# A change to a kernel

A Trainium2 kernel in Tile. Each change is traced through the code before it is run; then its result is given, and at the end why.

## The inputs

From the reference program:

~~~python
D_MODEL = 1024
BATCH = 1
SEQ = 256
DEPTH = 2
EPS = 1e-6
HEAD_DIM = 64
ATTN_PATTERNS = ((128, 1), (512, 4), (2048, 16))
N_ATTN_GROUPS = 3
HEADS_PER_GROUP = 8
N_ATTN_HEADS = N_ATTN_GROUPS * HEADS_PER_GROUP
ATTN_WIDTH = N_ATTN_HEADS * HEAD_DIM
ATTN_OUT_WIDTH = HEADS_PER_GROUP * HEAD_DIM
ROPE_THETA = 10000.0
SSD_WIDTH = 2 * D_MODEL
SSD_HEAD_DIM = 64
SSD_HEADS = SSD_WIDTH // SSD_HEAD_DIM
SSD_GROUPS = 8
SSD_HEADS_PER_GROUP = SSD_HEADS // SSD_GROUPS
SSD_STATE = 128
SSD_CHUNK = 128
SSD_CONV = 4
SSD_XBC_WIDTH = SSD_WIDTH + 2 * SSD_GROUPS * SSD_STATE
LRU_BLOCKS = 16
LRU_BLOCK_WIDTH = 80
LRU_WIDTH = LRU_BLOCKS * LRU_BLOCK_WIDTH
LRU_CONV = 4
LRU_C = 8.0
N_BRANCHES = 3
IN_SPLITS = (ATTN_WIDTH, ATTN_WIDTH, ATTN_WIDTH, SSD_WIDTH, SSD_XBC_WIDTH, SSD_HEADS,
             LRU_WIDTH, LRU_WIDTH, N_BRANCHES * D_MODEL)
IN_COLS = sum(IN_SPLITS)
MOE_GROUPS = 4
EXPERTS_PER_GROUP = 8
N_EXPERTS = MOE_GROUPS * EXPERTS_PER_GROUP
TOP_K = 2
~~~

The reference program's inputs, by name, type and shape:

~~~text
x: float32 [1, 256, 1024]
c: float32 [1, 1024]
positions: int32 [1, 256]
ada_w: float32 [2, 1024, 6144]
ada_b: float32 [2, 6144]
norm1_g: float32 [2, 1024]
norm2_g: float32 [2, 1024]
w_in: float32 [2, 1024, 16416]
ssd_conv_w: float32 [2, 4, 4096]
ssd_conv_b: float32 [2, 4096]
ssd_dt_bias: float32 [2, 32]
ssd_a_log: float32 [2, 32]
ssd_d: float32 [2, 32]
ssd_norm_g: float32 [2, 2048]
lru_conv_w: float32 [2, 4, 1280]
lru_conv_b: float32 [2, 1280]
lru_w_r: float32 [2, 16, 80, 80]
lru_b_r: float32 [2, 1280]
lru_w_i: float32 [2, 16, 80, 80]
lru_b_i: float32 [2, 1280]
lru_lambda: float32 [2, 1280]
w_br_attn: float32 [2, 512, 1024]
w_br_ssd: float32 [2, 2048, 1024]
w_br_lru: float32 [2, 1280, 1024]
w_out: float32 [2, 1024, 1024]
router_wg: float32 [2, 1024, 4]
router_bg: float32 [2, 4]
router_we: float32 [2, 1024, 4, 8]
router_be: float32 [2, 4, 8]
exp_w_gate: float32 [2, 32, 1024, 512]
exp_w_up: float32 [2, 32, 1024, 512]
exp_w_down: float32 [2, 32, 512, 1024]
final_g: float32 [1024]
~~~

## The kernel

This version passes the check below. Parts that the changes do not touch are left out, as marked.

~~~python
import math
from collections import deque
from contextlib import ExitStack
import numpy as np
import concourse.bass as bass
import concourse.tile as tile
from concourse import mybir
F32 = mybir.dt.float32
F32R = mybir.dt.float32r
I32 = mybir.dt.int32
AF = mybir.ActivationFunctionType
OP = mybir.AluOpType
AX = mybir.AxisListType
DEPTH = 2
EPS = 1e-6
NEG = -1e30
CAP = 64
SSD_EVERY = 3
N_PAGES, N_HALF = 41, 10
DENSE, BRANCH, OUT, MOE, MOE_END = (4, 8), (99, 9), (99, 6), (99, 4), (99, 18)
Q0, K0, V0, Z0, X0, DT0, LG0, LX0, MG0 = 0, 1536, 3072, 4608, 6656, 10752, 10784, 12064, 13344
def _chunks():
    ch = []
    def put(kind, i, c0, n=512):
        ch.append((kind, i, [(c0, c0 + n)]))
    b0, c0 = X0 + 2048, X0 + 3072
    for s in range(2):
        put("B", s, b0 + 512 * s)
        put("C", s, c0 + 512 * s)
        put("X", 2 * s, X0 + 1024 * s)
        put("X", 2 * s + 1, X0 + 1024 * s + 512)
    for g in range(3):
        put("v", g, V0 + 512 * g)
    for hp in range(4):
        for kind, base in (("q", Q0), ("k", K0)):
            ch.append((kind, hp, [(base + (8 * g + 2 * hp + j) * 64 + 32 * e, base + (8 * g + 2 * hp + j) * 64 + 32 * e + 32)
                                  for e in range(2) for g in range(3) for j in range(2)]))
    for i in range(4):
        put("z", i, Z0 + 512 * i)
    for n in range(2):
        put("m", (n, 1), MG0 + 1024 + 512 * n)
    put("lx", 0, LX0)
    put("lx", 1, LX0 + 512)
    ch.append(("lxg", 0, [(LX0 + 1024, LX0 + 1280), (LG0, LG0 + 256)]))
    put("lg", 0, LG0 + 256)
    put("lg", 1, LG0 + 768)
    for b in (0, 2):
        for n in range(2):
            put("m", (n, b), MG0 + 1024 * b + 512 * n)
    return ch
CHUNKS = _chunks()
CHUNK_W = [sum(hi - lo for lo, hi in pieces) for _, _, pieces in CHUNKS]
CHUNK_AT = [1024 * sum(CHUNK_W[:i]) for i in range(len(CHUNKS) + 1)]
def _straddles(i):
    return 0 < i < 10 and (128 * i) % 80 != 0
LRU_B = [0]
for _i in range(10):
    LRU_B.append(LRU_B[-1] + (4 if _straddles(_i) else 2))
_COLS = {}
# ... lines 60 to 65 left out
NCOL = _nc
_CONST = {}
# ... lines 68 to 70 left out
    def put(name, a):
        off = sum(p.shape[1] for p in parts)
        _CONST[name] = (off, off + a.shape[1])
        parts.append(np.ascontiguousarray(a, dtype=np.float32))
    le = (i[:, None] <= i[None, :]).astype(np.float32)
# ... lines 76 to 97 left out
CONSTS = _consts()
def bc(ap, shape):
    return ap.to_broadcast(shape)
class Pages:
    def __init__(self, pool, n):
        self.pool, self.n, self.live, self.on_free = pool, n, 0, None
        self.peak = 0
    def get(self, shape, dtype, name):
        assert self.live < self.n, name
        self.live += 1
        self.peak = max(self.peak, self.live)
        return self.pool.tile(shape, dtype, name=name, tag="page")
    def free(self, n=1):
        self.live -= n
        if self.on_free:
            self.on_free()
class Ring:
    def __init__(self, nc, pages, loads):
        self.nc, self.pages, self.loads = nc, pages, deque(loads)
        self.ready = deque()
        self.reserve = 0
        self.ahead = 8
        pages.on_free = self.pump
        self.on = False
    def start(self):
        self.on = True
        self.pump()
    def pump(self):
        while self.on and self.loads and len(self.ready) < self.ahead and self.pages.live < self.pages.n - self.reserve:
            self.issue()
    def issue(self):
        shape, src = self.loads.popleft()
        t = self.pages.get(shape, F32, "w")
        self.nc.sync.dma_start(t, src)
        self.ready.append(t)
    def take(self):
        if not self.ready:
            self.issue()
        t = self.ready.popleft()
        self.pump()
        return t
class Side:
    def __init__(self):
        self.clock, self.threads = 0, []
    def add(self, gen):
        self.threads.append([self.clock, gen])
    def tick(self, most=3):
        self.clock += 1
        n = 0
        for t in list(self.threads):
            if n >= most:
                break
            if t[0] <= self.clock:
                n += 1
                try:
                    t[0] = self.clock + next(t[1])
                except StopIteration:
                    self.threads.remove(t)
    def drain(self, keep=0):
        while len(self.threads) > keep:
            self.tick(99)
def trunk(tc, a, out, dbg=None):
    nc = tc.nc
    ctx = ExitStack()
    with ctx:
        cpool = ctx.enter_context(tc.tile_pool(name="const", bufs=1))
        small = ctx.enter_context(tc.tile_pool(name="small", bufs=1))
        ppool = ctx.enter_context(tc.tile_pool(name="pages", bufs=N_PAGES))
        psum = ctx.enter_context(tc.tile_pool(name="ps", bufs=1, space=bass.MemoryType.PSUM))
        Trunk(tc, nc, a, out, cpool, small, ppool, psum, dbg).run()
class Trunk:
    def __init__(self, tc, nc, a, out, cpool, small, ppool, psum, dbg):
        self.tc, self.nc, self.a, self.out = tc, nc, a, out
        self.cpool, self.small, self.psum = cpool, small, psum
        self.dbg = dbg
        self.pages = Pages(ppool, N_PAGES)
        self.side = Side()
        self.nmain = 0
        self.nsplit = 0
    def dump(self, name, ap):
        if self.dbg and name in self.dbg:
            self.nc.gpsimd.dma_start(self.dbg[name], ap)
    def const(self, name):
        lo, hi = _CONST[name]
        return self.cn[:, lo:hi]
    def col(self, l, name):
        lo, hi = _COLS[name]
        return self.cols[l][:, lo:hi]
    def k(self, shape, name, bufs=2, dtype=F32):
        return self.small.tile(shape, dtype, name=name, tag=name, bufs=bufs)
    def half(self, shape, name, dtype=F32):
        return self.small.tile(shape, dtype, name=name, tag="half", bufs=N_HALF)
    def warm(self, f, after):
        t = self.k([128, 1], "warm", 1)
        self.act(t, after, f, scale=0.0)
    def pm(self):
        t = self.psum.tile([128, 512], F32, name="pm", tag="pm", bufs=4)
        return t
    def ps(self):
        t = self.psum.tile([128, 512], F32, name="pside", tag="pside", bufs=4)
        return t
    def mm(self, o, l, r, start=True, stop=True):
        self.nc.tensor.matmul(o, l, r, start=start, stop=stop, skip_group_check=True)
    def mm3(self, o, lh, ll, rh, rl, start, stop):
        self.mm(o, lh, rh, start, False)
        self.mm(o, lh, rl, False, False)
        self.mm(o, ll, rh, False, stop)
    def tr(self, o, i):
        self.nc.tensor.transpose(o, i, self.ident)
    def act(self, o, i, f, **kw):
        self.nc.scalar.activation(out=o, in_=i, func=f, **kw)
    def copy(self, o, i):
        self.nc.scalar.activation(out=o, in_=i, func=AF.Copy)
    def tt(self, o, x, y, op):
        self.nc.vector.tensor_tensor(out=o, in0=x, in1=y, op=op)
    def ts(self, o, x, s1, op0, s2=None, op1=None):
        if op1 is None:
            self.nc.vector.tensor_scalar(o, x, s1, None, op0=op0)
        else:
            self.nc.vector.tensor_scalar(o, x, s1, s2, op0=op0, op1=op1)
    def stt(self, o, x, s, y, op0, op1):
        self.nc.vector.scalar_tensor_tensor(out=o, in0=x, scalar=s, in1=y, op0=op0, op1=op1)
    def rmax(self, o, x):
        self.nc.vector.tensor_reduce(out=o, in_=x, axis=AX.X, op=OP.max)
    def rsum(self, o, x):
        self.nc.vector.tensor_reduce(out=o, in_=x, axis=AX.X, op=OP.add)
    def split_act(self, hi, lo, src, n=None):
        self.copy(hi, src)
        self.tt(lo, src, hi.bitcast(F32), OP.subtract)
    def run(self):
        nc, a = self.nc, self.a
        self.cn = self.cpool.tile([128, CONSTS.shape[1]], F32, name="cn")
        self.cols = [self.cpool.tile([128, NCOL], F32, name=f"cols{l}") for l in range(DEPTH)]
        self.rows = [self.cpool.tile([128, 100], F32, name=f"rows{l}") for l in range(DEPTH)]
        self.x = [self.pages.get([128, 1024], F32, f"x{b}") for b in range(2)]
        cT = self.cpool.tile([128, 8], F32, name="cT")
        pos = self.cpool.tile([128, 2], I32, name="pos")
# ... lines 235 to 238 left out
        nc.scalar.dma_start(self.cn, a["consts"])
        nc.gpsimd.dma_start(pos, a["positions"])
        nc.gpsimd.dma_start(self.rows[0], a["rows"][0])
        nc.gpsimd.dma_start(self.cols[1], a["cols"][1])
        nc.gpsimd.dma_start(self.rows[1], a["rows"][1])
        self.ident = self.const("ident")
        self.eps = self.cpool.tile([128, 1], F32, name="eps")
        nc.vector.memset(self.eps, EPS)
        self.ler = self.cpool.tile([128, 128], F32R, name="ler")
        self.gtr = self.cpool.tile([128, 128], F32R, name="gtr")
        self.acol = [self.cpool.tile([128, 32], F32, name=f"acol{l}") for l in range(DEPTH)]
        ca = self.k([128, 8], "ca", 1)
        self.act(ca, cT, AF.Silu)
        self.c32 = self.cpool.tile([128, 8, 32], F32, name="c32")
        nc.vector.tensor_copy(self.c32, bc(ca[:, :, None], [128, 8, 32]))
        jobs = self.jobs = [self.layer_jobs(l) for l in range(DEPTH)]
        loads = []
        for l in range(DEPTH):
            for phase in jobs[l]:
                for j in phase:
                    loads += j.loads
            loads += self.expert_loads(l)
        self.ring = Ring(nc, self.pages, loads)
        self.norm_claim(True)
        self.ring.reserve, self.ring.ahead = 6, 99
        self.ring.start()
        self.pos_in = pos
        for l in range(DEPTH):
            self.layer(l, jobs[l])
        self.final()
    def rope_tables(self, pos):
        nc = self.nc
        pf = self.k([128, 2], "pf", 1)
        nc.vector.tensor_copy(pf, pos)
        self.cos = self.cpool.tile([128, 2, 32], F32, name="cos")
        self.sin = self.cpool.tile([128, 2, 32], F32, name="sin")
        self.nsin = self.cpool.tile([128, 2, 32], F32, name="nsin")
        ang = self.k([128, 2, 32], "ang", 1)
        kk = self.k([128, 2, 32], "angk", 1)
        for b in range(2):
            self.ts(ang[:, b], self.const("freq"), pf[:, b:b + 1], OP.mult)
        big = 12582912.0
        self.ts(kk, ang, 1.0 / (2 * math.pi), OP.mult, big, OP.add)
        self.ts(kk, kk, big, OP.subtract)
        c1 = 6.28125
        c2 = 0.0019350051879882812
        c3 = 2 * math.pi - c1 - c2
        for c in (c1, c2, c3):
            self.stt(ang, kk, -c, ang, OP.mult, OP.add)
        self.ts(ang, ang, math.pi - 1e-6, OP.min, -(math.pi - 1e-6), OP.max)
        self.act(self.sin, ang, AF.Sin)
        self.stt(kk, ang, -1.0, ang, OP.mult, OP.max)
        self.ts(kk, kk, -1.0, OP.mult, math.pi / 2, OP.add)
        self.act(self.cos, kk, AF.Sin)
        self.ts(self.nsin, self.sin, -1.0, OP.mult)
    def ada_job(self, l, n, kind, i):
        return Job(self, "ada", [([128, 2, 512], self.a["ada_w"][l, n, q]) for q in range(4)], (l, n, kind, i))
    def ada_finish(self, job):
# ... lines 297 to 311 left out
        for t in range(4):
            self.mm(p[:, t:t + 1], co[:, t * 128:(t + 1) * 128], sel)
        o = self.acol[l][:, i:i + 4]
        bias = {0: "bsc1", 8: "bsh1", 16: "bsc2", 24: "bsh2"}[i - i % 8]
        b = self.col(l, bias)[:, i % 8:i % 8 + 4]
        self.tt(o, p[:, 0:4], b, OP.add)
        if i < 8 or 16 <= i < 24:
            g = self.col(l, "n1" if i < 8 else "n2")[:, i % 8:i % 8 + 4]
            self.stt(o, o, 1.0, g, OP.add, OP.mult)
    def rstd(self, o, ss, n):
        self.act(o, ss, AF.Sqrt, scale=1.0 / n, bias=self.eps)
        self.nc.vector.reciprocal(o, o)
    def norm(self, b, junk):
        ss = self.k([128, 2], "ss", 4)
        for n in range(2):
            sl = slice(512 * n, 512 * n + 512)
            self.act(junk[:, sl], self.x[b][:, sl], AF.Square, accum_out=ss[:, n:n + 1])
            if n == 0:
                self.ts(ss[:, 0:1], ss[:, 0:1], 1.0 / 1024, OP.mult, EPS, OP.add)
        r = self.k([128, 1], "rs", 4)
        self.act(r, ss[:, 1:2], AF.Sqrt, scale=1.0 / 1024, bias=ss[:, 0:1])
        self.nc.vector.reciprocal(r, r)
        return r
    def norm_claim(self, split):
        self.xn = [self.pages.get([128, 1024], F32, "xn") for b in range(2)]
        self.hT = [self.pages.get([128, 4, 256], F32, "hT") for h in range(2)]
        if split:
            self.hh = [self.pages.get([128, 4, 256], F32R, "hh") for h in range(2)]
            self.hl = [self.pages.get([128, 4, 256], F32R, "hl") for h in range(2)]
    def normed(self):
        for b in range(2):
            r = self.norm(b, self.xn[b])
            self.ts(self.xn[b], self.x[b], r, OP.mult)
        return r
    def norm_T(self, l, which, split, then=None):
        gs = self.acol[l][:, 16 * which:16 * which + 8]
        sh = self.acol[l][:, 16 * which + 8:16 * which + 16]
        for kp in range(4):
            p = self.ps().rearrange("p (k t) -> p k t", k=2)
            for k in range(2):
                kc = 2 * kp + k
                for b in range(2):
                    self.tr(p[:, k, b * 128:(b + 1) * 128], self.xn[b][:, kc * 128:(kc + 1) * 128])
            for k in range(2):
                kc = 2 * kp + k
                o = self.hT[kc // 4][:, kc % 4]
                if k:
                    self.act(o, p[:, k], AF.Identity, scale=gs[:, kc:kc + 1], bias=sh[:, kc:kc + 1])
                else:
                    self.ts(o, p[:, k], gs[:, kc:kc + 1], OP.mult, sh[:, kc:kc + 1], OP.add)
            if split:
                h, s = kp // 2, slice(2 * (kp % 2), 2 * (kp % 2) + 2)
                self.split_act(self.hh[h][:, s], self.hl[h][:, s], self.hT[h][:, s])
            if then:
                then(kp)
    def layer_jobs(self, l):
        a = self.a
        pre = []
        if l == 0:
            for i, n in ((0, 2), (4, 3), (8, 0), (12, 1)):
                pre.append(self.ada_job(0, n, "c", i))
        main = []
        extra = [self.ada_job(l, n, "c", i) for i, n in ((16, 8), (20, 9), (24, 6), (28, 7))]
        if l == 0:
            extra += [self.ada_job(1, n, "c", i) for i, n in ((0, 2), (4, 3), (8, 0), (12, 1))]
        gates = [self.ada_job(l, n, "g", i) for i, n in ((0, 4), (1, 5), (2, 10), (3, 11))]
        for ci, (kind, i, _) in enumerate(CHUNKS):
            w = CHUNK_W[ci]
            at = a["w_in"][l:l + 1, CHUNK_AT[ci]:CHUNK_AT[ci + 1]].rearrange("o (q p k n) -> (o q) p k n", q=4, p=128, k=2)
            main.append(Job(self, "tok" if kind in "qkvm" else "feat", [([128, 2, w], at[q]) for q in range(4)], (l, kind, i), w))
            if ci == 0:
                main.append(Job(self, "dt", [([128, 8, 32], a["w_dt"][l])], (l,)))
            if kind == "m":
                n, b = i
                lo, hi = {1: (0, 8), 0: (8, 10), 2: (10, 15)}[b]
                main.append(Job(self, "branch", [([128, 2, 512], a["w_br"][l, n, q]) for q in range(lo, hi)], (l, n, b)))
            if kind == "lg" and i == 1:
                main.append(Job(self, "lru", [([128, LRU_B[2 * q + 2] - LRU_B[2 * q], 128],
                                               a["lru_w"][l][:, LRU_B[2 * q]:LRU_B[2 * q + 2]]) for q in range(5)], (l,)))
            if ci >= 1 and extra:
                main.append(extra.pop(0))
            if kind in ("lx", "lxg", "lg") and gates:
                main.append(gates.pop(0))
        assert not extra and not gates
        loads = []
        for h in range(2):
            for n in range(2):
                loads += [([128, 2, 512], a["w_out"][l, n, 2 * h + q]) for q in range(2)]
        main.append(Job(self, "out", loads, (l,)))
        return [pre, main]
    def layer(self, l, phases):
        self.l = l
        if l == 0:
            self.gate = {}
            self.begin(phases[0])
            self.normed()
            self.rope_tables(self.pos_in)
            self.nc.vector.tensor_copy(self.ler, self.const("le"))
            self.nc.vector.tensor_copy(self.gtr, self.const("gt"))
            self.go_on()
            self.begin(phases[1])
        else:
            self.normed()
        self.layer_start(l)
        self.wr = self.k([128, 8, 36], "wr", 1)
        self.nc.gpsimd.dma_start(self.wr, self.a["w_router"][l])
        self.ring.ahead, self.ring.reserve = DENSE
        self.norm_T(l, 0, True)
        self.dump(f"hT{l}", self.hT[0])
        self.pages.free(4)
        self.go_on()
        self.dump(f"x1_{l}", self.x[0])
        self.moe(l)
        self.dump(f"x2_{l}", self.x[0])
    LEAD = 4
    def begin(self, jobs):
        self.seq = [(j, q) for j in jobs for q in range(len(j.loads))]
        self.split_to = 0
        self.prepare_to(self.LEAD)
    def prepare_to(self, n):
        while self.split_to < min(n, len(self.seq)):
            j, q = self.seq[self.split_to]
            j.prepare(q)
            self.split_to += 1
    def go_on(self):
        pend = None
        for i, (j, q) in enumerate(self.seq):
            if q == 0 and j.kind == "tok" and j.arg[1] == "m" and j.arg[2][1] != 1:
                self.ring.ahead, self.ring.reserve = BRANCH
            if j.kind == "out":
                self.ring.ahead, self.ring.reserve = OUT
                if q == 0:
                    self.norm_claim(False)
            self.prepare_to(i + self.LEAD + 1)
            j.product(q)
            if pend is not None:
                pend.finish()
                pend = None
            if q == len(j.loads) - 1:
                pend = j
            self.side.tick()
        if pend is not None:
            pend.finish()
        self.side.drain()
    def softplus(self, o, x, n):
        u = self.k([128, n], "sp_u", 1)
        s = self.k([128, n], "sp_s", 1)
        q = self.k([128, n], "sp_q", 1)
        p = self.k([128, n], "sp_p", 1)
        self.stt(u, x, -1.0, x, OP.mult, OP.max)
        self.act(u, u, AF.Exp, scale=-1.0)
        self.ts(s, u, 2.0, OP.add)
        self.nc.vector.reciprocal(s, s)
        self.tt(s, s, u, OP.mult)
        self.tt(q, s, s, OP.mult)
        self.ts(p, q, 1.0 / 17, OP.mult)
        for c in (15, 13, 11, 9, 7, 5, 3):
            self.stt(p, p, 1.0 / c, q, OP.add, OP.mult)
# ... lines 470 to 472 left out
    def layer_start(self, l):
        self.xbc, self.yT, self.merged, self.rot = {}, {}, {}, {}
        self.lx, self.lg, self.vt = {}, {}, {}
        self.attn_left = 4
        self.ssd_left = 8
        self.dt = None
    def dt_start(self, l, bank):
        t = self.half([128, 256], "dtT")
        self.copy(t, bank[:, 0:256])
        self.side.add(self.dt_part(l, t))
    def dt_part(self, l, dT):
# ... lines 484 to 488 left out
        rows = self.rows[l]
# ... lines 490 to 500 left out
        av = self.av = self.k([128, 2, 32], "av", 2)
# ... lines 502 to 507 left out
        p = self.ps()
        self.mm(p[:, 0:32], self.const("gt"), av[:, 0])
        self.dec = self.k([128, 32], "dec", 2)
        self.act(self.dec, p[:, 0:32], AF.Exp)
        self.dump(f"dt{l}", dt)
        self.dt = dt
    def chunk_done(self, job):
        l, kind, i = job.arg
        B = job.banks
        if kind in ("B", "C", "X"):
# ... lines 518 to 522 left out
            self.act(page, page, AF.Silu)
            self.xbc[kind, i] = page
            if kind == "X" and i % 2:
                s = i // 2
                self.side.add(self.ssd_groups(l, range(4 * s, 4 * s + 4)))
        elif kind in ("q", "k"):
            self.rot[kind, i] = [self.rope(B[b], b) for b in range(2)]
            if kind == "k":
                self.side.add(self.attn_pair(l, i))
        elif kind == "v":
            v = self.pages.get([128, 2, 512], F32, "v")
            for b in range(2):
                self.copy(v[:, b], B[b])
            self.vt[i] = v
        elif kind in ("lx", "lxg", "lg"):
            for t in range(4):
                src = B[t // 2][:, (t % 2) * 256:(t % 2) * 256 + 256]
                if kind == "lx" or (kind == "lxg" and t < 2):
                    ti = 4 * i + t if kind == "lx" else 8 + t
                    if ti % 4 == 0:
                        self.lx[ti // 4] = self.third(ti // 4, "lx")
                    self.conv(self.lx[ti // 4][:, ti % 4], src, self.col(l, "lcw")[:, ti * 4:ti * 4 + 4],
                              self.col(l, "lcb")[:, ti:ti + 1])
                else:
                    ti = t - 2 if kind == "lxg" else 2 + 4 * i + t
                    if ti % 4 == 0:
                        self.lg[ti // 4] = self.third(ti // 4, "lg")
                    self.copy(self.lg[ti // 4][:, ti % 4], src)
        elif kind == "z":
            z = self.pages.get([128, 4, 256], F32, "z")
            for t in range(2):
                self.copy(z[:, 2 * t:2 * t + 2], B[t])
            if i == 0:
                self.zT = ([], [])
# ... lines 557 to 563 left out
    def conv(self, o, src, w, b):
        self.act(o, src, AF.Identity, scale=w[:, 3:4], bias=b)
        for s in (1, 2, 3):
            self.stt(o[:, s:], src[:, :256 - s], w[:, 3 - s:4 - s], o[:, s:], OP.mult, OP.add)
    def rope(self, src, b):
        o = self.half([128, 6, 2, 32], "rot")
        t = self.half([128, 6, 2, 32], "rott")
        s4 = src[:, 0:384].rearrange("p (e h f) -> p e h f", e=2, h=6)
        self.tt(o.rearrange("p h e f -> p e h f"), s4, bc(self.cos[:, b][:, None, None, :], [128, 2, 6, 32]), OP.mult)
        self.tt(t[:, :, 0], s4[:, 1], bc(self.nsin[:, b][:, None, :], [128, 6, 32]), OP.mult)
        self.tt(t[:, :, 1], s4[:, 0], bc(self.sin[:, b][:, None, :], [128, 6, 32]), OP.mult)
        self.tt(o, o, t, OP.add)
        return o
    def attn_pair(self, l, hp):
        T = {}
# ... lines 579 to 600 left out
        for gs in ((0, 1), (2,)):
# ... lines 602 to 613 left out
        P = [[Pa[:, j], Pb[j]] for j in range(2)]
# ... lines 615 to 624 left out
        py = self.ps()
# ... lines 626 to 643 left out
        hi, lo = self.rot[0]
# ... lines 645 to 649 left out
    def ssd_groups(self, l, groups):
        yield 1
        while self.dt is None:
            yield 1
        for g in groups:
            self.ssd_group(l, g)
            yield SSD_EVERY
        self.pages.free(2)
    def ssd_group(self, l, g):
        Bt = self.xbc["B", g // 4][:, g % 4]
        Ct = self.xbc["C", g // 4][:, g % 4]
        X = self.xbc["X", g // 2]
        xo = 2 * (g % 2)
        hs = slice(4 * g, 4 * g + 4)
        le = bc(self.const("le")[:, None, :], [128, 4, 128])
        L = self.pages.get([128, 2, 4, 128], F32, "L")
        for c in range(2):
            R = self.pages.get([128, 2, 4, 128], F32R, "R")
# ... lines 668 to 683 left out
        D = self.pages.get([128, 1024], F32, "D")
        xd = D[:, 0:512].rearrange("p (c h d) -> p c h d", c=2, h=4)
        x0 = D[:, 512:768].rearrange("p (h d) -> p h d", h=4)
        E = D[:, 768:1024].rearrange("p (j t) -> p j t", j=2)
# ... lines 688 to 721 left out
        hi = self.pages.get([128, 4, 256], F32R, "yzh")
        lo = self.pages.get([128, 4, 256], F32R, "yzl")
# ... lines 724 to 742 left out
    def third(self, u, name, dtype=F32):
        return self.pages.get([128, 4, 256], dtype, name) if u < 2 else self.half([128, 2, 256], name, dtype)
# ... lines 745 to 748 left out
        def x(i):
            return self.lx[i // 4][:, i % 4]
        def done(i):
            p = self.lp.pop(i)
            r, ig = self.lr[i // 4][:, i % 4], self.li[i // 4][:, i % 4]
            self.act(r, p[:, 0], AF.Sigmoid, bias=self.col(l, "lbr")[:, i:i + 1])
            self.act(ig, p[:, 1], AF.Sigmoid, bias=self.col(l, "lbi")[:, i:i + 1])
            self.act(self.lt[i // 4][:, i % 4], r, AF.Tanh, scale=self.k8[:, 0, i:i + 1])
            self.tt(ig, ig, x(i), OP.mult)
# ... lines 758 to 805 left out
    def wait(self, b):
        while b not in self.yT:
            self.side.tick(99)
        return self.yT[b]
    def branch_done(self, job):
        l, n, b = job.arg
        B = job.banks
# ... lines 813 to 824 left out
        if b == 2:
# ... lines 826 to 828 left out
            for u in range(2):
                p = self.ps()
                for t in range(2):
                    for bb in range(2):
                        kc = 2 * u + t
                        self.tr(p[:, t * 256 + bb * 128:t * 256 + bb * 128 + 128], mg[:, bb, kc * 128:(kc + 1) * 128])
                p3 = p.rearrange("p (t f) -> p t f", t=2)
                self.split_act(hi[:, 2 * u:2 * u + 2], lo[:, 2 * u:2 * u + 2], p3)
            self.pages.free()
            self.yT[3 + n] = ([hi], [lo])
            if n == 1:
                self.warm(AF.Sqrt, mg[:, 1, 0:1])
                self.pages.free(4)
    def out_done(self, job):
        g = self.gate[job.arg[0], 0]
        for n in range(2):
            for b in range(2):
                t = self.half([128, 512], "ot")
                sl = slice(512 * n, 512 * n + 512)
                self.tt(t, job.banks[2 * n + b], g[:, sl], OP.mult)
                self.tt(self.x[b][:, sl], self.x[b][:, sl], t, OP.add)
        self.pages.free(5)
    def expert_loads(self, l):
        a, out = self.a, []
        for i in range(16):
            for w, nq in (("exp_g", 4), ("exp_u", 4), ("exp_d", 4)):
                for q in range(nq):
                    for e in (2 * i, 2 * i + 1):
                        out.append(([128, 2, 512], a[w][l, e, q]))
        return out
    def logits(self, bank, kp):
        for kc in (2 * kp, 2 * kp + 1):
            for b in range(2):
                self.mm(bank[:, b * 36:b * 36 + 36], self.hT[kc // 4][:, kc % 4, b * 128:(b + 1) * 128], self.wr[:, kc],
                        kc + b == 0, kc == 7)
    def route(self, l, bank):
        nc = self.nc
        lg = bank[:, 0:72].rearrange("p (b e) -> p b e", b=2)
        bias = self.rows[l][:, 64:100][:, None, :]
        gl = self.k([128, 2, 4], "rgl", 1)
        le = self.k([128, 2, 4, 8], "rle", 1)
        self.tt(gl, lg[:, :, 0:4], bc(bias[:, :, 0:4], [128, 2, 4]), OP.add)
        self.tt(le.rearrange("p b g e -> p b (g e)"), lg[:, :, 4:36], bc(bias[:, :, 4:36], [128, 2, 32]), OP.add)
        self.dump(f"lg{l}", le)
        le = le.rearrange("p b g e -> p (b g) e")
        m = self.k([128, 2, 1], "rm", 1)
        oh = self.k([128, 2, 4], "roh", 1)
        eg = self.k([128, 2, 4], "reg", 1)
        pg = self.k([128, 2, 1], "rpg", 1)
        m1 = self.k([128, 8, 1], "rm1", 1)
        m2 = self.k([128, 8, 1], "rm2", 1)
        o1 = self.k([128, 8, 8], "ro1", 1)
        o2 = self.k([128, 8, 8], "ro2", 1)
        lx = self.k([128, 8, 8], "rlx", 1)
        def first_max(o, x, mx, wts, r, n):
            t = self.k([128, r, 1], f"rfm{r}", 2)
            self.rmax(mx, x)
            yield
            self.tt(o, x, bc(mx, [128, r, n]), OP.is_equal)
            yield
            self.tt(o, o, bc(wts[:, None, :], [128, r, n]), OP.mult)
            yield
            self.rmax(t, o)
            yield
            self.tt(o, o, bc(t, [128, r, n]), OP.is_equal)
            yield
        def experts():
            yield from first_max(o1, le, m1, self.const("w8"), 8, 8)
            self.stt(lx, o1, -3e38, le, OP.mult, OP.add)
            yield
            yield from first_max(o2, lx, m2, self.const("w8"), 8, 8)
        def groups():
            yield from first_max(oh, gl, m, self.const("w4"), 2, 4)
            self.tt(eg, gl, bc(m, [128, 2, 4]), OP.subtract)
            yield
            self.act(eg, eg, AF.Exp)
            yield
            self.rsum(pg, eg)
            yield
# ... lines 908 to 913 left out
        A = self.k([128, 2, 4, 8], "rA", 1)
# ... lines 915 to 928 left out
        e4 = e2.rearrange("p (b g) e -> p b (g e)", b=2)
        self.ts(w1, e4, 1.0, OP.add)
        self.tt(w1, w1, bc(pg, [128, 2, 4]), OP.mult)
        nc.vector.reciprocal(w1, w1)
        self.tt(w1, w1, oh, OP.mult)
        self.tt(w2, w1, e4, OP.mult)
        W = self.W = self.k([128, 2, 32], "rW", 1)
        r8 = lambda ap: bc(ap.rearrange("p b g -> p (b g)")[:, :, None], [128, 8, 8])
        self.tt(o1, o1, r8(w1), OP.mult)
        self.tt(o2, o2, r8(w2), OP.mult)
# ... lines 939 to 943 left out
        mf = self.k([128, 1], "rmf", 1)
        def rest():
            self.stt(self.wo, self.pos, float(CAP) + 0.5, W, OP.is_gt, OP.mult)
            self.rmax(mf, p2[:, 64:96])
            nc.vector.tensor_copy(self.most, mf)
        return rest
    def moe(self, l):
        nc, ring, pages = self.nc, self.ring, self.pages
        xn = self.xn
        self.warm(AF.Exp, self.normed())
        bank = self.pm()
        self.norm_T(l, 1, False, lambda kp: self.logits(bank, kp))
        rest = self.route(l, bank)
        pages.free(2)
        acol = self.acol[l]
        gs, sh = acol[:, 16:24], acol[:, 24:32]
        g2 = self.gate[l, 1]
        st = {}
        def gather(i):
            SS = self.half([128, 2, 2, 128], "S")
            S, Sw = SS[:, 0], SS[:, 1]
            at = [(b, e, slice(64 * e, 64 * e + 64), self.pos[:, b, 2 * i + e:2 * i + e + 1]) for b in range(2) for e in range(2)]
            for b, e, sl, pe in at:
                self.ts(S[:, b, sl], self.const("slot"), pe, OP.is_equal)
            for b, e, sl, pe in at:
                self.ts(Sw[:, b, sl], self.const("slot"), pe, OP.is_equal, self.W[:, b, 2 * i + e:2 * i + e + 1], OP.mult)
            xe = pages.get([128, 8, 128], F32, "xe")
            for h in range(2):
                p = self.ps().rearrange("p (k s) -> p k s", k=4)
                for k in range(4):
                    kc = 4 * h + k
                    for b in range(2):
                        self.mm(p[:, k], xn[b][:, kc * 128:(kc + 1) * 128], S[:, b], b == 0, b == 1)
                for k in range(4):
                    kc = 4 * h + k
                    if k % 2:
                        self.act(xe[:, kc], p[:, k], AF.Identity, scale=gs[:, kc:kc + 1], bias=sh[:, kc:kc + 1])
                    else:
                        self.ts(xe[:, kc], p[:, k], gs[:, kc:kc + 1], OP.mult, sh[:, kc:kc + 1], OP.add)
            p = self.ps()
            for b in range(2):
                self.tr(p[:, b * 128:(b + 1) * 128], Sw[:, b])
            SwT = self.half([128, 2, 128], "SwT")
            nc.vector.tensor_copy(SwT.rearrange("p b t -> p (b t)"), p[:, 0:256])
            st[i] = (xe, SwT)
        def up_part(i):
            xe, SwT = st[i]
            pb = []
            for w in range(2):
                p = self.pm()
                for q in range(4):
                    wa, wb = ring.take(), ring.take()
                    for k in range(2):
                        kc = 2 * q + k
                        for e, wt in ((0, wa), (1, wb)):
                            self.mm(p[64 * e:64 * e + 64], xe[:, kc, 64 * e:64 * e + 64], wt[:, k], kc == 0, kc == 7)
                    pages.free(2)
                pb.append(p)
            pages.free()
            av = self.half([128, 512], "ea")
            self.act(av, pb[0], AF.Silu)
            self.tt(av, av, pb[1], OP.mult)
            return av
        def down_part(i, av):
            p = self.ps()
            for k in range(4):
                self.tr(p[:, k * 128:(k + 1) * 128], av[:, k * 128:(k + 1) * 128])
            aT = self.half([128, 4, 128], "eaT")
            self.copy(aT.rearrange("p k s -> p (k s)"), p)
            ye = pages.get([128, 1024], F32, "ye")
            for n in range(2):
                p = self.pm()
                for q in range(2):
                    wa, wb = ring.take(), ring.take()
                    for k in range(2):
                        kc = 2 * q + k
                        for e, wt in ((0, wa), (1, wb)):
                            self.mm(p[64 * e:64 * e + 64], aT[:, kc, 64 * e:64 * e + 64], wt[:, k], kc == 0, kc == 3)
                    pages.free(2)
                sl = slice(512 * n, 512 * n + 512)
                self.tt(ye[:, sl], p, g2[:, sl], OP.mult)
            return ye
        def combine(i, ye):
            SwT = st[i][1]
            for n in range(2):
                for b in range(2):
                    p = self.ps()
                    sl = slice(512 * n, 512 * n + 512)
                    self.mm(p, SwT[:, b], ye[:, sl])
                    self.tt(self.x[b][:, sl], self.x[b][:, sl], p, OP.add)
            pages.free()
        gather(0)
        ring.ahead, ring.reserve = MOE
        ring.pump()
        rest()
        ye = None
        for i in range(16):
            if i == 13:
                ring.ahead, ring.reserve = MOE_END
            av = up_part(i)
            if i == 15:
                self.warm(AF.Sqrt, av[:, 0:1])
            if ye is not None:
                combine(i - 1, ye)
            if i + 1 < 16:
                gather(i + 1)
            if i == 14 and l + 1 < DEPTH:
                keep = self.xn, self.hT
                self.norm_claim(True)
                nxt = self.xn, self.hT
                self.xn, self.hT = keep
            ye = down_part(i, av)
        if l + 1 < DEPTH:
            self.begin(self.jobs[l + 1][1])
        combine(15, ye)
        self.overflow(l, xn)
        pages.free(3)
        if l + 1 < DEPTH:
            self.xn, self.hT = nxt
    def overflow(self, l, xn):
        nc, tc, a = self.nc, self.tc, self.a
        flag = nc.values_load(self.most[0:1, 0:1], min_val=0, max_val=256)
        with tc.If(flag > CAP):
            hT = self.hT = [self.pages.get([128, 4, 256], F32, "hT") for h in range(2)]
            self.norm_T(l, 1, False)
            with tc.For_i(0, 32, 1) as e:
                pw = {}
                for w in ("exp_g", "exp_u"):
                    pw[w] = [self.pm(), self.pm()]
                    for q in range(4):
                        t = self.pages.pool.tile([128, 2, 512], F32, name="ow", tag="page")
                        nc.sync.dma_start(t, a[w][l, bass.ds(e, 1), q].rearrange("o p k n -> (o p) k n"))
                        for k in range(2):
                            kc = 2 * q + k
                            for b in range(2):
                                self.mm(pw[w][b], hT[kc // 4][:, kc % 4, b * 128:(b + 1) * 128], t[:, k], kc == 0, kc == 7)
                aT = []
                for b in range(2):
                    av = self.half([128, 512], "oa")
                    self.act(av, pw["exp_g"][b], AF.Silu)
                    self.tt(av, av, pw["exp_u"][b], OP.mult)
                    p = self.ps()
                    for k in range(4):
                        self.tr(p[:, k * 128:(k + 1) * 128], av[:, k * 128:(k + 1) * 128])
                    t = self.half([128, 4, 128], "oaT")
                    self.copy(t.rearrange("p k s -> p (k s)"), p)
                    aT.append(t)
                for n in range(2):
                    pd = [self.pm(), self.pm()]
                    for q in range(2):
                        t = self.pages.pool.tile([128, 2, 512], F32, name="ow", tag="page")
                        nc.sync.dma_start(t, a["exp_d"][l, bass.ds(e, 1), 2 * n + q].rearrange("o p k n -> (o p) k n"))
                        for k in range(2):
                            kc = 2 * q + k
                            for b in range(2):
                                self.mm(pd[b], aT[b][:, kc], t[:, k], kc == 0, kc == 3)
                    sl = slice(512 * n, 512 * n + 512)
                    for b in range(2):
                        t = self.half([128, 512], "oy")
                        self.tt(t, pd[b], self.gate[l, 1][:, sl], OP.mult)
                        self.stt(self.x[b][:, sl], t, self.wo[:, b, bass.ds(e, 1)], self.x[b][:, sl], OP.mult, OP.add)
            self.pages.free(2)
    def final(self):
        nc = self.nc
        fg = self.pages.get([128, 1024], F32, "fg")
        src = self.a["final_g"]
        nc.gpsimd.dma_start(fg, bass.AP(tensor=src.tensor, offset=src.offset, ap=[[0, 128], [1, 1024]]))
        for b in range(2):
            o = self.pages.get([128, 1024], F32, "o")
            r = self.norm(b, o)
            self.stt(o, self.x[b], r, fg, OP.mult, OP.mult)
            nc.sync.dma_start(self.out[b * 128:(b + 1) * 128], o)
class Job:
    def __init__(self, T, kind, loads, arg, width=512):
        self.T, self.kind, self.loads, self.arg, self.width = T, kind, loads, arg, width
        self.hl = {}
    def prepare(self, q):
        T = self.T
# ... lines 1122 to 1126 left out
        hi = T.pages.get(shape, F32R, "wh")
        lo = T.pages.get(shape, F32R, "wl")
# ... lines 1129 to 1140 left out
        self.hl[q] = (hi, lo)
# ... lines 1142 to 1166 left out
        hi, lo = self.hl.pop(q)
# ... lines 1168 to 1204 left out
    def finish(self):
        T = self.T
        if self.kind in ("lru", "dt"):
            return
        {"ada": T.ada_finish, "tok": T.chunk_done, "feat": T.chunk_done, "branch": T.branch_done,
         "out": T.out_done}[self.kind](self)
def _tiles(w, rows, n):
    lead = w.shape[:-2]
    k = len(lead)
    w = w.reshape(lead + (rows // 256, 2, 128, n, 512))
    return np.ascontiguousarray(w.transpose(tuple(range(k)) + (k + 3, k, k + 2, k + 1, k + 4)))
def lay_out(inp):
    L = DEPTH
    f = {k: np.asarray(v) for k, v in inp.items()}
    def cols(v):
        return v.reshape(L, -1, 128).transpose(0, 2, 1)
# ... lines 1221 to 1240 left out
        at, before = slice(128 * i, 128 * i + 128), slice(128 * i - 128, 128 * i)
# ... lines 1242 to 1268 left out
def kernel(**inputs):
# ... lines 1270 to 1273 left out
    for name, arr in lay_out(inputs).items():
        arrays[f"in_{name}_dram"] = arr
        args[name] = nc.dram_tensor(f"in_{name}_dram", arr.shape, mybir.dt.from_np(arr.dtype), kind="ExternalInput").ap()
    out = nc.dram_tensor("out_0_dram", (256, 1024), F32, kind="ExternalOutput").ap()
# ... lines 1278 to 1282 left out
~~~

## The check

Each version is built for the chip and then run in the instruction-level simulator with its race detector on. The run must end, and the outputs must be finite and agree with the reference within bounds. A version can fail by a data race, a semaphore race, a deadlock, NaN or inf, wrong values, a read of memory that it has not written, or a refusal by the build. The simulator fills memory that was never written with NaN and refuses most reads of bytes that still belong to an earlier tile. Tile gives a tile its slot at its first write; tiles of one tag take their slots in the order in which the code first writes them, while other ready work may be reordered; a deadlock over slots is found when the kernel is built.

## Change 1, to the kernel above

~~~diff
--- before.py
+++ after.py
@@ -259,7 +259,7 @@
                     loads += j.loads
             loads += self.expert_loads(l)
         self.ring = Ring(nc, self.pages, loads)
-        self.norm_claim(True)
+        self.dense_claim()
         self.ring.reserve, self.ring.ahead = 6, 99
         self.ring.start()
         self.pos_in = pos
@@ -332,38 +332,67 @@
         self.act(r, ss[:, 1:2], AF.Sqrt, scale=1.0 / 1024, bias=ss[:, 0:1])
         self.nc.vector.reciprocal(r, r)
         return r
-    def norm_claim(self, split):
-        self.xn = [self.pages.get([128, 1024], F32, "xn") for b in range(2)]
-        self.hT = [self.pages.get([128, 4, 256], F32, "hT") for h in range(2)]
-        if split:
-            self.hh = [self.pages.get([128, 4, 256], F32R, "hh") for h in range(2)]
-            self.hl = [self.pages.get([128, 4, 256], F32R, "hl") for h in range(2)]
-    def normed(self):
+    def dense_claim(self):
+        self.hT, self.hh, self.hl = [[self.pages.get([128, 4, 256], d, n) for h in range(2)]
+                                     for n, d in (("hT", F32), ("hh", F32R), ("hl", F32R))]
+    def dense_norm(self, l):
+        self.dg = []
         for b in range(2):
-            r = self.norm(b, self.xn[b])
-            self.ts(self.xn[b], self.x[b], r, OP.mult)
-        return r
-    def norm_T(self, l, which, split, then=None):
-        gs = self.acol[l][:, 16 * which:16 * which + 8]
-        sh = self.acol[l][:, 16 * which + 8:16 * which + 16]
+            d = self.half([128, 128], "dg")
+            self.ts(d, self.ident, self.norm(b, self.hh[b].bitcast(F32).rearrange("p k t -> p (k t)")), OP.mult)
+            self.dg.append(d)
+    def dense_T(self, l):
         for kp in range(4):
             p = self.ps().rearrange("p (k t) -> p k t", k=2)
             for k in range(2):
                 kc = 2 * kp + k
                 for b in range(2):
-                    self.tr(p[:, k, b * 128:(b + 1) * 128], self.xn[b][:, kc * 128:(kc + 1) * 128])
+                    self.mm(p[:, k, b * 128:(b + 1) * 128], self.x[b][:, kc * 128:(kc + 1) * 128], self.dg[b])
+            h, s = kp // 2, slice(2 * (kp % 2), 2 * (kp % 2) + 2)
+            self.modulate(l, 0, kp, p)
+            self.split_act(self.hh[h][:, s], self.hl[h][:, s], self.hT[h][:, s])
+        self.pages.free(2)
+    def modulate(self, l, which, kp, p):
+        gs = self.acol[l][:, 16 * which:16 * which + 8]
+        sh = self.acol[l][:, 16 * which + 8:16 * which + 16]
+        for k in range(2):
+            kc = 2 * kp + k
+            o = self.hT[kc // 4][:, kc % 4]
+            if k:
+                self.act(o, p[:, k], AF.Identity, scale=gs[:, kc:kc + 1], bias=sh[:, kc:kc + 1])
+            else:
+                self.ts(o, p[:, k], gs[:, kc:kc + 1], OP.mult, sh[:, kc:kc + 1], OP.add)
+    def x_T(self, kp, xn):
+        p = self.ps().rearrange("p (k t) -> p k t", k=2)
+        for k in range(2):
+            kc = 2 * kp + k
+            for b in range(2):
+                self.tr(p[:, k, b * 128:(b + 1) * 128], xn[b][:, kc * 128:(kc + 1) * 128])
+        return p
+    def router_start(self, l):
+        gs, sh = self.acol[l][:, 16:24], self.acol[l][:, 24:32]
+        wr = self.k([128, 8, 36], "wr", 1)
+        self.nc.gpsimd.dma_start(wr, self.a["w_router"][l])
+        yield 1
+        p = self.ps()
+        for kc in range(8):
+            self.mm(p[:, 0:36], bc(sh[:, kc:kc + 1], [128, 128]), wr[:, kc], kc == 0, kc == 7)
+        self.rbias = self.k([128, 36], "rbias", 1)
+        self.tt(self.rbias, p[:, 0:36], self.rows[l][:, 64:100], OP.add)
+        self.tt(wr, wr, bc(gs[:, :, None], [128, 8, 36]), OP.mult)
+        self.wr = wr
+    def logits(self, n):
+        if n == 0:
+            self.lbank = self.pm()
+        for kp in (2 * n, 2 * n + 1):
+            p = self.x_T(kp, self.x)
+            o = self.hT[kp // 2][:, 2 * (kp % 2):2 * (kp % 2) + 2]
+            self.copy(o[:, 0], p[:, 0])
+            self.nc.vector.tensor_copy(o[:, 1], p[:, 1])
             for k in range(2):
                 kc = 2 * kp + k
-                o = self.hT[kc // 4][:, kc % 4]
-                if k:
-                    self.act(o, p[:, k], AF.Identity, scale=gs[:, kc:kc + 1], bias=sh[:, kc:kc + 1])
-                else:
-                    self.ts(o, p[:, k], gs[:, kc:kc + 1], OP.mult, sh[:, kc:kc + 1], OP.add)
-            if split:
-                h, s = kp // 2, slice(2 * (kp % 2), 2 * (kp % 2) + 2)
-                self.split_act(self.hh[h][:, s], self.hl[h][:, s], self.hT[h][:, s])
-            if then:
-                then(kp)
+                for b in range(2):
+                    self.mm(self.lbank[:, b * 36:b * 36 + 36], o[:, k, b * 128:(b + 1) * 128], self.wr[:, kc], kc + b == 0, kc == 7)
     def layer_jobs(self, l):
         a = self.a
         pre = []
@@ -404,21 +433,18 @@
         if l == 0:
             self.gate = {}
             self.begin(phases[0])
-            self.normed()
+            self.dense_norm(l)
             self.rope_tables(self.pos_in)
             self.nc.vector.tensor_copy(self.ler, self.const("le"))
             self.nc.vector.tensor_copy(self.gtr, self.const("gt"))
             self.go_on()
-            self.begin(phases[1])
         else:
-            self.normed()
+            self.dense_norm(l)
+        self.begin(phases[1])
         self.layer_start(l)
-        self.wr = self.k([128, 8, 36], "wr", 1)
-        self.nc.gpsimd.dma_start(self.wr, self.a["w_router"][l])
         self.ring.ahead, self.ring.reserve = DENSE
-        self.norm_T(l, 0, True)
+        self.dense_T(l)
         self.dump(f"hT{l}", self.hT[0])
-        self.pages.free(4)
         self.go_on()
         self.dump(f"x1_{l}", self.x[0])
         self.moe(l)
@@ -441,7 +467,8 @@
             if j.kind == "out":
                 self.ring.ahead, self.ring.reserve = OUT
                 if q == 0:
-                    self.norm_claim(False)
+                    self.xn, self.hT = [[self.pages.get([128, 1024], F32, n).rearrange(r, t=256) for b in range(2)]
+                                        for n, r in (("xn", "p (k t) -> p (k t)"), ("hT", "p (k t) -> p k t"))]
             self.prepare_to(i + self.LEAD + 1)
             j.product(q)
             if pend is not None:
@@ -529,6 +556,8 @@
             self.rot[kind, i] = [self.rope(B[b], b) for b in range(2)]
             if kind == "k":
                 self.side.add(self.attn_pair(l, i))
+                if i == 3:
+                    self.side.add(self.router_start(l))
         elif kind == "v":
             v = self.pages.get([128, 2, 512], F32, "v")
             for b in range(2):
@@ -847,6 +876,7 @@
                 sl = slice(512 * n, 512 * n + 512)
                 self.tt(t, job.banks[2 * n + b], g[:, sl], OP.mult)
                 self.tt(self.x[b][:, sl], self.x[b][:, sl], t, OP.add)
+            self.logits(n)
         self.pages.free(5)
     def expert_loads(self, l):
         a, out = self.a, []
@@ -856,19 +886,13 @@
                     for e in (2 * i, 2 * i + 1):
                         out.append(([128, 2, 512], a[w][l, e, q]))
         return out
-    def logits(self, bank, kp):
-        for kc in (2 * kp, 2 * kp + 1):
-            for b in range(2):
-                self.mm(bank[:, b * 36:b * 36 + 36], self.hT[kc // 4][:, kc % 4, b * 128:(b + 1) * 128], self.wr[:, kc],
-                        kc + b == 0, kc == 7)
-    def route(self, l, bank):
+    def route(self, l, r):
         nc = self.nc
-        lg = bank[:, 0:72].rearrange("p (b e) -> p b e", b=2)
-        bias = self.rows[l][:, 64:100][:, None, :]
         gl = self.k([128, 2, 4], "rgl", 1)
         le = self.k([128, 2, 4, 8], "rle", 1)
-        self.tt(gl, lg[:, :, 0:4], bc(bias[:, :, 0:4], [128, 2, 4]), OP.add)
-        self.tt(le.rearrange("p b g e -> p b (g e)"), lg[:, :, 4:36], bc(bias[:, :, 4:36], [128, 2, 32]), OP.add)
+        for o, lo, hi in ((gl, 0, 4), (le.rearrange("p b g e -> p b (g e)"), 4, 36)):
+            for b in range(2):
+                self.stt(o[:, b], self.lbank[:, 36 * b + lo:36 * b + hi], r[b], self.rbias[:, lo:hi], OP.mult, OP.add)
         self.dump(f"lg{l}", le)
         le = le.rearrange("p b g e -> p (b g) e")
         m = self.k([128, 2, 1], "rm", 1)
@@ -950,10 +974,13 @@
     def moe(self, l):
         nc, ring, pages = self.nc, self.ring, self.pages
         xn = self.xn
-        self.warm(AF.Exp, self.normed())
-        bank = self.pm()
-        self.norm_T(l, 1, False, lambda kp: self.logits(bank, kp))
-        rest = self.route(l, bank)
+        r = []
+        for b in range(2):
+            r.append(self.norm(b, xn[b]))
+        self.warm(AF.Exp, r[1])
+        for b in range(2):
+            self.ts(xn[b], self.x[b], r[b], OP.mult)
+        rest = self.route(l, r)
         pages.free(2)
         acol = self.acol[l]
         gs, sh = acol[:, 16:24], acol[:, 24:32]
@@ -1004,12 +1031,14 @@
             self.act(av, pb[0], AF.Silu)
             self.tt(av, av, pb[1], OP.mult)
             return av
-        def down_part(i, av):
+        def turn(av):
             p = self.ps()
             for k in range(4):
                 self.tr(p[:, k * 128:(k + 1) * 128], av[:, k * 128:(k + 1) * 128])
             aT = self.half([128, 4, 128], "eaT")
             self.copy(aT.rearrange("p k s -> p (k s)"), p)
+            return aT
+        def down_part(i, aT):
             ye = pages.get([128, 1024], F32, "ye")
             for n in range(2):
                 p = self.pm()
@@ -1038,34 +1067,33 @@
         rest()
         ye = None
         for i in range(16):
+            if i == 8:
+                ring.reserve = 10
+            if i == 10:
+                self.overflow(l, xn)
+                ring.ahead, ring.reserve = MOE
             if i == 13:
                 ring.ahead, ring.reserve = MOE_END
             av = up_part(i)
             if i == 15:
                 self.warm(AF.Sqrt, av[:, 0:1])
+            aT = turn(av)
             if ye is not None:
                 combine(i - 1, ye)
             if i + 1 < 16:
                 gather(i + 1)
             if i == 14 and l + 1 < DEPTH:
-                keep = self.xn, self.hT
-                self.norm_claim(True)
-                nxt = self.xn, self.hT
-                self.xn, self.hT = keep
-            ye = down_part(i, av)
-        if l + 1 < DEPTH:
-            self.begin(self.jobs[l + 1][1])
+                self.dense_claim()
+            ye = down_part(i, aT)
         combine(15, ye)
-        self.overflow(l, xn)
         pages.free(3)
-        if l + 1 < DEPTH:
-            self.xn, self.hT = nxt
     def overflow(self, l, xn):
         nc, tc, a = self.nc, self.tc, self.a
         flag = nc.values_load(self.most[0:1, 0:1], min_val=0, max_val=256)
         with tc.If(flag > CAP):
             hT = self.hT = [self.pages.get([128, 4, 256], F32, "hT") for h in range(2)]
-            self.norm_T(l, 1, False)
+            for kp in range(4):
+                self.modulate(l, 1, kp, self.x_T(kp, xn))
             with tc.For_i(0, 32, 1) as e:
                 pw = {}
                 for w in ("exp_g", "exp_u"):
~~~

### Trace

1. The diff, hunk by hunk.
   - `run`: `norm_claim(True)` (8 pages) becomes `dense_claim()` (6 pages: hT, hh, hl).
   - Norm block: `dense_norm` uses `hh[b]` as scratch and builds two `dg` tiles (tag half). `dense_T` multiplies x by `dg` into ps banks. `modulate`, `x_T` and `router_start` (tags wr, rbias; one ps bank) are new. `logits(n)` uses one pm bank.
   - `layer`: `begin(phases[1])` now serves both layers, and the wr load leaves.
   - `go_on`: claims xn and hT through `rearrange`.
   - `chunk_done`: starts `router_start` at k chunk 3.
   - `out_done`: calls `logits(n)`.
   - `route`: takes `r` and uses `stt`.
   - `moe`: separate norms, `turn` split out, overflow moved to trip 10, claim of 6 at trip 14.
   - `overflow`: `x_T` plus `modulate`.

2. `dense_norm`. Scratch is `self.hh[b].bitcast(F32).rearrange("p k t -> p (k t)")`, [128, 1024], covered by two 512-wide Squares. `d` = ident times r per partition, so it is a diagonal matrix. `split_act` later rewrites hh in full: kp 0 and 1 fill hh[0] k 0..3, kp 2 and 3 fill hh[1]. Does a matmul ever see the F32 junk? The products follow `dense_T` in code order on the same tile, so Tile orders them. Whether the builder objects to an F32-typed earlier write on a tile later read as F32R is not shown by any line; the last writer is an F32R activation. This remains a residual risk.

3. `dense_T`. `self.mm(p[:, k, ...], self.x[b][:, kc*128:...], self.dg[b])` gives x.T @ diag(r): out[feature, token] = x·r, which is what the old transpose of xn gave. `start` and `stop` default to True. Four matmuls share one bank, each clearing bits. The Trainium skill's PSUM page says a clear touches bits and not data, and none of the four accumulates, so the data stand. The bank is 2 × 256 fp32 = 2 KiB, exactly one.

4. dg lifetime. In layer 0 the dg pair stays live across `go_on` of phase 0. That takes 2 of 10 half slots, and the four ada jobs follow. `ada_finish` is partly left out, but its `co` is consumed in the same finish. Nothing there can need dg's release in order to proceed, since eight slots remain.

5. Page accounting, dense. Old: 8 claimed, `free(4)` afterwards, 4 left. New: 6 claimed, `free(2)` in `dense_T`, 4 left (hh, hl). The last read of hT is the `split_act` just before that free, so count and access agree.

6. `router_start`. Are acol columns 16..31 written by then? `extra` jobs go out from ci = 1: i = 16, 20, 24, 28 at ci 1 to 4. k3 is ci 18 (8 B/C/X chunks, 3 v, then q and k pairs). They finish far earlier. Matmul: lhsT is sh broadcast to [128, 128], rhs is wr[:, kc] [128, 36], so each output row is sh·W, and `rbias` adds the row bias. The zero-step stationary operand is an ordinary element step along the partition. wr is scaled in place after the matmuls read it; Tile orders that write after the reads.

7. Is `self.wr` set before `logits`? The thread needs two turns. Between k3 and the out job come z (4 chunks, 4 ticks each), m, lx, lg and branch jobs, each piece ticking, and `wait(b)` ticks with 99 whenever a branch result is missing. At most three due threads run per tick, but the earlier ones sleep (`yield SSD_EVERY`) or end. Two turns in that many ticks are ample. The ps bank is taken and consumed without a yield, so this thread never holds one. `attn_pair` and `ssd_group` bank use is left out.

8. `logits(n)` and pm slots. The out job owns two pm banks; banks[2] and banks[3] are ps banks. At n = 0 both `tt` reads of banks[0] and banks[1] precede `self.logits(0)`; banks[2] and [3] are read later by instructions that do not need lbank. No cycle forms. At n = 0, kp 0 and 1 use x columns 0..511, just updated for both b; n = 1 uses 512..1023. Only `kc + b == 0` starts; b = 1 columns have clear bits and overwrite. Across n the group stays open, and no other start targets that bank.

9. `route`. New logit = r·(x @ (gs·W)) + sh·W + bias, algebraically the old one. `stt` has one PSUM tensor (lbank), an SBUF scalar r[b], and SBUF rbias: legal. Shapes are [128, 4] and [128, 32]. Only rounding differs.

10. xn and hT claim. `"p (k t) -> p (k t)"` with t = 256 keeps [128, 1024]; hT becomes [128, 4, 256]. In `moe`, xn is first written by `norm` as scratch, then by `ts`, before `gather(0)`. `pages.free(2)` follows logits, hT's last read.

11. `turn` before `combine`. Half tiles live in a middle trip i: SwT(i-1), SwT(i), ea, eaT, then SS and SwT(i+1): six of ten. ps banks rotate and each is consumed in place.

12. `overflow` at trip 10: could `self.pages.free(2)` inside `tc.If` pump a ring load into the conditional block? That load would be skipped and later read unwritten. At trip 8 `ring.reserve = 10`, so pump stops at live 31. Trips 8 and 9 take 24 pages each, draining from about 37. Late in trip 9: xe(10) and ye raise live to 33 from 31, the first `free(2)` gives 31, later ones 29 pumped back to 31. Trips 10 to 15 still need 6 × 24 = 144 loads against about 24 ready, so loads remain and live is 31 on entry. The hT claim makes 33, the free makes 31, and `live < 41 - 10` is false: no issue. Eight slots remain for `ow`.

13. What does overflow read at trip 10? xn, gate[l, 1], wo and most are live (`rest()` ran, `free(3)` comes later). pm: pw takes four, and none is live outside. x gains its term early, but combine only adds, so the sum is the same. Its `self.hT` is overwritten by `dense_claim` at trip 14, after the block, so layer 1 gets the right tiles.

14. Trip 14 and layer 1. MOE_END caps the ring at live 23; six claims and later 8 prepared pages fit in 41. In layer 1 `dense_norm` now precedes `begin(phases[1])`; the ring take order is unchanged, since nothing is taken between.

15. Weighing. The riskiest place is the free inside the conditional, closed by `ring.reserve = 10` at trip 8. Next is wr being set in a side thread, closed by the ticks from k3 to out. The F32 scratch write into an F32R tile stays open only as a builder question. The forecast is that the version passes; a build refusal is the likeliest alternative.

Verdict before the run: it passes the check (chance of passing: 74 in 100).

### Result

The version deadlocked.

~~~text
DeadlockException: Deadlock detected!
Tile hT_8115 (needed by I-8114, BassTileConditionalBlock from kernel.py::1093) is waiting for a slot of tag 'page' of pool 'pages' (bufs=41); only 31 of that tag's slots are held (by gate_5034, w_7939, w_7941, w_7947, w_7949, w_7955, w_7957, w_7963, w_7965, w_7972, w_7974, w_7980, w_7982, w_7988, w_7990, w_7996, w_7998, w_8000, w_8024, w_8077, w_8079, w_8087, w_8089, w_8095, w_8097, x0_72, x1_73, xe_8035, xn_6085, xn_6086, ye_8067), but this control-flow block can't start until as many are free as its body uses.
If the tiles on a line above must be live at the same time, raise bufs= for their tag or give some of them another tag.
  line 1306, in kernel: with tile.TileContext(nc) as tc:
~~~

## Trying a fix

The message leaves the conditional block of `overflow` waiting for `hT_8115` with 31 of 41 `page` slots held, so 10 are free, fewer than its body uses. The held list is `x0`, `x1`, one gate, two `xn`, `xe`, `ye` and 24 `w`. The body names two `hT`, eight `ow` for `exp_g` and `exp_u`, and four `ow` for `exp_d`: up to 14 at once. Loads prefetched for trips after the block cannot be consumed before it, so nothing frees more. The move to trip 10 under `ring.reserve = 10` set this off; that line caps live pages at 31. A repair must leave at least 14 free. Changing this cap keeps the early overflow; 18, already used by `MOE_END`, adds four spare.

~~~diff
--- before.py
+++ after.py
@@ -1069,5 +1069,5 @@
         for i in range(16):
             if i == 8:
-                ring.reserve = 10
+                ring.reserve = 18
             if i == 10:
                 self.overflow(l, xn)
~~~

Trips 8 and 9 take 48 loads, enough to drain from about 37 live pages to 23 at the block, leaving 18 free for 14. Inside it the count goes 25, then 23 after `free(2)`, so no load is pumped. The body also names eight `half` tiles while `SwT(9)` and `SwT(10)` hold two of ten, an exact fit. That, and build questions hidden behind the deadlock, are the remaining risks; passing is likelier. Chance of passing: 77 in 100.

The patched version was refused by the build.

~~~text
DOES NOT COMPILE: [INTERNAL_ERROR] [NCC_INLA001] Unhandled exception with message: === BIR verification failed ===
Reason: Instruction output is consumed by FP32r matmult I-351 but is not rounded to FP32r
Instruction: I-157
Opcode: Activation
Instruction Source: (Activation: I-157)Source Kernel "kernel:"File "kernel.py",line 208
Output index: 0
Argument AP:
Access Pattern: [[1024,128],[1,512]]
Offset: 0
Memory Location: {hh_97}@SB<0,175328>(128x4096)#Internal DebugInfo: <hh_97||[128, 4, 256]>
[cut]
~~~

### A second try, on top of the first

The first try's fault is gone: the version now builds past the slots, and the refusal that the deadlock hid shows. The message names Activation `I-157`, whose output in `hh_97` feeds FP32r matmult `I-351` without being rounded to FP32r. Its pattern covers 512 columns from offset 0: the first `Square` of `norm`, at b = 0. `dense_norm` hands `norm` the F32R tile `hh[b]` through `bitcast(F32)`, so junk enters it unrounded. `split_act` overwrites it before the products, yet the verifier still counts the write; the second half and `hh[1]` have the same slip. A repair can supply scratch that no F32R matmul reads. `hT[b]` is F32, equally wide, already claimed, and unused until `modulate`; `xn` and the output page serve the other calls and are F32.

~~~diff
--- before.py
+++ after.py
@@ -340,5 +340,5 @@
         for b in range(2):
             d = self.half([128, 128], "dg")
-            self.ts(d, self.ident, self.norm(b, self.hh[b].bitcast(F32).rearrange("p k t -> p (k t)")), OP.mult)
+            self.ts(d, self.ident, self.norm(b, self.hT[b].rearrange("p k t -> p (k t)")), OP.mult)
             self.dg.append(d)
     def dense_T(self, l):
~~~

Both `hh` tiles then receive only the F32R writes of `split_act`, as before the change. `hT[b]` takes the Squares and is rewritten in full by `modulate` before `split_act` reads it; both uses lie between claim and `free(2)`, so no page count moves. The first writes of `hT` and `hh` change order, all within counted slots. Another build rule, perhaps on the zero-step stationary operand in `router_start`, could still show. Passing is likelier. Chance of passing: 84 in 100.

The patched version passed the check.

The run confirms the two patches together on the check; nothing ran on a chip. Both cure: eighteen slots stay free for the block, and the Squares write F32 scratch. The second changes no value that a product reads, since `split_act` already rewrote `hh` in full before the products; it meets the builder's rule. The message does not print how many slots the body uses: 14 is the number of `page` tiles that it names, while the runs show only that 10 free slots are too few and that the version with reserve 18 passes. So "at least 14" in the first try is an estimate. Given up are eight pages of the change's prefetch cap, from trip 8 to the block. A reserve of 14, also enough by the count, was not run. That `I-157` belongs to "b = 0" is likely, not printed: its offset and width fix the half of the tile, not b.

## Why change 1 failed

Tile schedules an `If` as a discrete unit, so the slots that its body needs must be free together before it starts, beside tiles whose readers stand after it. Before the change `overflow` stood behind the last expert product, with `MOE_END` set.

The second rule is the builder's, as its message puts it for an Activation: one whose output an FP32r matmul is held to consume must round it. As the refusal shows, the verifier applies this to a tile's earlier write even though an F32R write replaces it before the products. Before the change the Squares went to `xn`, an F32 tile.

On a chip. The build stops while the instructions are being ordered, so no program exists and nothing reaches a chip.

The trace in hindsight. Step 12 derived 31 live pages correctly, then closed with "Eight slots remain for `ow`" without counting the `ow` tiles. It took for granted that twelve tiles could rotate through eight slots. `Pages.live` never counts them, because they bypass `pages.get`, so the `assert` could not warn.

Step 15 is right that `ring.reserve = 10` closes the risk of the free, but it did not see that this reserve is too small for the block, so its forecast of a pass is false. Step 13 checked what the block reads and counted `pm`, but not pages.

Step 2 put its finger on the second fault and left it open. Its comfort, that "the last writer is an F32R activation", did not satisfy the verifier. The deadlock hid that refusal until the first patch. The patched version keeps `overflow` at trip 10 and moves the scratch to `hT`.

To carry over. When a conditional block with its own pool tiles moves to an earlier point, count every tile its body writes in each tag, including those taken past the page counter, and compare with the slots free there while tiles whose readers come after the block stay held. As many free slots as tiles is the safe count, not always the least: this body names eight `pm` tiles for a tag with four buffers, and the patched version passes, so tiles can reuse slots inside a body. Keep scratch that is not rounded to F32R out of tiles that F32R matmuls read, even where it is overwritten first.
